# A change to a kernel

A Trainium2 kernel in raw Bass. Each change is traced through the code before it is run; then its result is given, and at the end why.

## The inputs

From the reference program:

~~~python
D_MODEL = 1024
BATCH = 1
SEQ = 256
DEPTH = 2
CTX_LEN = 256
GRID_W = 64
N_HEADS = 8
HEAD_DIM = 64
ATT_W = N_HEADS * HEAD_DIM
WIN_ROWS = 8
WIN_COLS = 16
HY_W = 512
HY_ORDER = 2
HY_SHORT = 3
HY_EMB = 33
HY_BANDS = (HY_EMB - 1) // 2
HY_FILT = 64
HY_DECAY_TARGET = 1e-2
HY_FAST_PCT = 0.3
HY_SLOW_PCT = 1.5
HY_MAX_DECAY = math.log(HY_DECAY_TARGET) / HY_FAST_PCT
HY_MIN_DECAY = math.log(HY_DECAY_TARGET) / HY_SLOW_PCT
HY_DECAY_SHIFT = 0.05
PROJ_W = 3 * ATT_W + 3 * HY_W + 2 * D_MODEL
D_FF = 2816
N_EXPERTS = 8
TOP_K = 2
N_DENSE = (DEPTH + 1) // 2
N_MOE = DEPTH // 2
N_MOD = 6
EPS = 1e-6
kernel_name = "hybrid_na_hyena_moe_dit_block"
_drawn_inputs = setup_inputs
def setup_inputs(seed: int = 0) -> dict:
    key = jax.random.key(seed)
    ks = jax.random.split(key, 32)
    f32 = jnp.float32
    def nrm(k, shape, s):
        return s * jax.random.normal(k, shape, f32)
    D = D_MODEL
    return {
        'x': nrm(ks[0], (BATCH, SEQ, D), 1.0),
        'c': nrm(ks[1], (BATCH, D), 1.0),
        'ctx': nrm(ks[2], (BATCH, CTX_LEN, D), 1.0),
        'c_ctx': nrm(ks[3], (D,), 1.0),
        'w_mod': nrm(ks[4], (DEPTH, D, N_MOD * D), 0.5 * D ** -0.5),
        'b_mod': nrm(ks[5], (DEPTH, N_MOD * D), 0.02),
        'norm1_g': 1.0 + nrm(ks[6], (DEPTH, D), 0.02),
        'norm2_g': 1.0 + nrm(ks[7], (DEPTH, D), 0.02),
        'w_in': nrm(ks[8], (DEPTH, D, PROJ_W), D ** -0.5),
        'rpb': nrm(ks[9], (DEPTH, N_HEADS, 2 * WIN_ROWS - 1, 2 * WIN_COLS - 1), 0.1),
        'hy_conv_w': nrm(ks[10], (DEPTH, HY_SHORT, 3 * HY_W), HY_SHORT ** -0.5),
        'hy_conv_b': nrm(ks[11], (DEPTH, 3 * HY_W), 0.02),
        'hy_w1': nrm(ks[12], (DEPTH, HY_EMB, HY_FILT), HY_EMB ** -0.5),
        'hy_b1': nrm(ks[13], (DEPTH, HY_FILT), 0.1),
        'hy_w2': nrm(ks[14], (DEPTH, HY_FILT, HY_FILT), HY_FILT ** -0.5),
        'hy_b2': nrm(ks[15], (DEPTH, HY_FILT), 0.1),
        'hy_w3': nrm(ks[16], (DEPTH, HY_FILT, HY_ORDER * HY_W), 0.05 * HY_FILT ** -0.5),
        'hy_freq': 1.0 + nrm(ks[17], (DEPTH, 2, HY_FILT), 0.02),
        'hy_bias': nrm(ks[18], (DEPTH, HY_ORDER, HY_W), 0.5),
        'w_pa': nrm(ks[19], (DEPTH, ATT_W, D), ATT_W ** -0.5),
        'w_pb': nrm(ks[20], (DEPTH, HY_W, D), HY_W ** -0.5),
        'w_o': nrm(ks[21], (DEPTH, D, D), D ** -0.5),
        'ffn_w1': nrm(ks[22], (N_DENSE, D, D_FF), D ** -0.5),
        'ffn_w3': nrm(ks[23], (N_DENSE, D, D_FF), D ** -0.5),
        'ffn_w2': nrm(ks[24], (N_DENSE, D_FF, D), D_FF ** -0.5),
        'moe_router': nrm(ks[25], (N_MOE, D, N_EXPERTS), D ** -0.5),
        'moe_w1': nrm(ks[26], (N_MOE, N_EXPERTS, D, D_FF), D ** -0.5),
        'moe_w3': nrm(ks[27], (N_MOE, N_EXPERTS, D, D_FF), D ** -0.5),
        'moe_w2': nrm(ks[28], (N_MOE, N_EXPERTS, D_FF, D), D_FF ** -0.5),
        'final_g': 1.0 + nrm(ks[29], (D,), 0.02),
    }
def setup_inputs(seed=0):
    import zlib
    import numpy as np
    out = dict(_drawn_inputs(seed))
    spreads = {}
    factors = {'norm1_g': 6.966,
     'norm2_g': 15.917,
     'rpb': 48.185,
     'hy_conv_b': 8.0,
     'hy_b1': 3.435,
     'hy_b2': 2.899,
     'hy_freq': 8.0,
     'final_g': 8.87}
    for name, (base, spread) in spreads.items():
        noise = np.random.default_rng([zlib.crc32(name.encode()), seed]).standard_normal(out[name].shape)
        drawn = base * np.exp(spread * noise) if base else spread * noise
        out[name] = __import__('jax').numpy.asarray(drawn.astype(out[name].dtype))
    for name, factor in factors.items():
        out[name] = (out[name] * factor).astype(out[name].dtype)
    return out
~~~

## The kernel

This version passes the check below. Parts that the changes do not touch are left out, as marked.

~~~python
import math
from contextlib import ExitStack
import numpy as np
import concourse.bass as bass
from concourse import mybir
F32 = mybir.dt.float32
R32 = mybir.dt.float32r
U32 = mybir.dt.uint32
ALU = mybir.AluOpType
ACT = mybir.ActivationFunctionType
AX = mybir.AxisListType.X
P = 128
D = 1024
DK = D // P
L = 256
TOK = 2 * L
PROJ = 5120
ATT_W, HY_W = 512, 512
# ... lines 19 to 28 left out
BINS = 128
HALF = 64
# ... lines 31 to 50 left out
SHIFT1, SCALE1, GATE1, SHIFT2, SCALE2, GATE2 = range(6)
CAP, GRP = 96, 32
ROUNDS = 3
FF_W = (256, 256, 192)
# ... lines 55 to 58 left out
GATHERS = ((0, 1), (2, 3, 4), (5, 6, 7))
# ... lines 60 to 63 left out
for e_ in range(8):
    SEQ += [(e_, "up1", 0), (e_, "up3", 0)] + [(e_ - 1, "down", 2)] * (e_ > 0)
    SEQ += [(e_, "up1", 1), (e_, "up3", 1), (e_, "down", 0), (e_, "up1", 2), (e_, "up3", 2), (e_, "down", 1)]
SEQ.append((7, "down", 2))
def units_of(kind, r):
    return 3 if kind == "down" and r == 2 else 4
FIRST = {s_: sum(units_of(*q_[1:]) for q_ in SEQ[:i_]) for i_, s_ in enumerate(SEQ)}
N_EXPERT_UNITS = sum(units_of(*q_[1:]) for q_ in SEQ)
def unit_bases():
    base, n = [{}, {}], 0
    for l in range(2):
        stages = [("u", U_U), ("qkv", QKV_U), ("merge", MERGE_U), ("wo", WO_U)]
        if l == 0:
            stages += [("up", UP_U), ("down", DOWN_U)]
# ... lines 78 to 81 left out
def build(nc, t, out):
    base, n_units = unit_bases()
    top = ExitStack()
    with top:
# ... lines 86 to 91 left out
        def part_of(name, spec=None, **sizes):
            a = SMALL_AT[name]
            ap = small[:, a:a + dict(SMALL)[name]]
            return ap.rearrange(spec, **sizes) if spec else ap
# ... lines 96 to 116 left out
        PS = top.enter_context(nc.psum_tensor("psum", [P, 8, 512], F32))
# ... lines 118 to 124 left out
        HH = sb(st, "h_hi", [P, DK, TOK], R32)
        HL = sb(st, "h_lo", [P, DK, TOK], R32)
        def place(name, kb, shape, dt=F32):
            with ExitStack() as here:
                if kb:
                    sb(here, "gap_" + name, [P, int(kb * 256)])
                return sb(here, name, shape, dt)
        spec = place("filter_spectra", 0, [BINS, 2, 5, HY_W])
        dftf = place("dft_forward", 20, [P, 2, 4 * BINS])
        dfti = place("dft_inverse", 24, [BINS, 3, L])
# ... lines 135 to 137 left out
        arg = place("sine_argument", 37, [P, 2, L])
        turns = place("sine_turns", 39, [P, L])
        spart = place("sine_part", 40, [P, L])
        act0 = place("filter_act0", 41, [P, L])
        mrow0 = place("first_rows", 42, [P, BLK])
# ... lines 143 to 149 stand in the diff
        fw3s = [fw3[:], mring[:, 0, 0:2 * HY_W].rearrange("p (o c) -> p o c", o=2)]
        mslots = [place("mod0_units_a", 84, [P, 2048]), place("mod0_units_b", 92, [P, 2048]),
                  place("mod0_units_c", 51, [P, 2048])]
        mslot1, mslot2 = place("mod0_units_d", 27, [P, 2048]), place("mod0_units_e", 59, [P, 2048])
        mslots_late = [place(f"mod0_units_late{n}", kb, [P, 2048]) for n, kb in enumerate((0, 8, 16, 28))]
        VT = place("tokens_major", 51, [P, 2, HY_W])
        Y = place("product_spectrum", 59, [BINS, 3, HY_W])
        pt = place("product_terms", 75, [BINS, 2, HY_W])
# ... lines 158 to 164 left out
        S = place("scores", 75, [P, 2, TOK])
# ... lines 166 to 224 left out
        evac = sem("evac")
# ... lines 226 to 234 left out
        f_pe, f_po, f_ac, f_dv = (sem("f_" + s) for s in ("pe", "po", "ac", "dv"))
# ... lines 236 to 259 left out
        z_d, z_yh, z_yl, z_c = (sem("z_" + s) for s in ("down", "yh", "yl", "copy"))
# ... lines 261 to 273 left out
        evb, n = [{}, {}], 0
        for l in range(2):
            n += 2 * (l == 0)
            for name, count in (("u", U_U), ("qkv", QKV_U), ("merge", 0), ("wo", WO_U)) + \
                    ((("up", 0), ("down", DK)) if l == 0 else ()):
                evb[l][name] = n
# ... lines 280 to 286 stand in the diff
        items_before = [0, 16, 32, 48, 56]
        def unit_at(g, e, kind, r):
            return N_EXPERT_UNITS * g + FIRST[e, kind, r]
        def done_at(g, e, kind, r):
            return unit_at(g, e, kind, r) + units_of(kind, r)
        def y_before(g, e):
# ... lines 293 to 307 left out
        def up_out(bank, w):
            return PS[:, bank:bank + 2, :].rearrange("p b (r f) -> p (b r) f", f=BLK)[:, 0:ROUNDS, 0:w]
        def part_out(bank, r, w):
            return PS[:, bank + r // 2, r % 2 * BLK:r % 2 * BLK + w]
        block = top.enter_context(nc.Block())
        @block.sync
        def _(sp):
# ... lines 315 to 326 left out
            for l in range(2):
                b = base[l]
                if l == 0:
# ... lines 330 to 334 left out
                    sp.dma_start(dftks[0][:], t["dftk"]).then_inc(tap_in[0], 16)
# ... lines 336 to 358 left out
                for first, gate, proj in ((0, OFF_GB, 4), (8, OFF_GA, 0)):
                    for i in range(4):
                        free(b["merge"] + first + 2 * i)
                        load(0, 0, raw[:, 0, :], unit(t["w_in"][l], gate // BLK + i))
                        free(b["merge"] + first + 2 * i + 1)
# ... lines 364 to 372 left out
                if l == 0:
# ... lines 374 to 377 left out
                    def down_loads(i):
                        for s in range(2):
                            free(b["down"] + 2 * i + s)
# ... lines 381 to 416 left out
        def _(pool):
# ... lines 418 to 436 left out
            for l in range(2):
                if l == 1:
                    load(decays[1][:], t["decay"], tap_in[1])
                    load(dftks[1][:], t["dftk"], tap_in[1])
                    pool.wait_ge(unit_done, base[0]["down"])
# ... lines 442 to 462 left out
        def _(act):
            A = nc.scalar.activation
            def hi(u, s, half, n=2048):
# ... lines 466 to 468 left out
                A(WH[:, s, 0:n], raw[:, s, 0:n], ACT.Copy).then_inc(hi_done, 1)
            def gate_hi(u, i, j):
# ... lines 471 to 476 left out
                A(to, of, ACT.Copy).then_inc(hi_done if j else half_hi, 1)
# ... lines 478 to 480 left out
            def norm_square(q, k):
                c0 = norm_c0[q]
                if q >= 4:
                    if k >= 4:
                        act.wait_ge(n_pe, 8 * q + k - 3)
                    A(last_square(k), X[:, k, L:TOK], ACT.Square).then_inc(n_sq, 1)
# ... lines 487 to 489 left out
                elif 8 * q + k >= 2:
                    act.wait_ge(n_pe, 8 * q + k - 1)
                slot = k % 2
                A(sq[:, slot, c0:TOK], X[:, k, c0:TOK], ACT.Square).then_inc(n_sq, 1)
            def root_table():
                A(unused[:], eps[:, 0:1], ACT.Sqrt)
            def norm_root(q):
                c0 = norm_c0[q]
                act.wait_ge(n_pe, 8 * q + 8)
                A(rs[:, c0:TOK], PS[:, 0 if q >= 4 else 7, c0:TOK], ACT.Sqrt, bias=eps[:, 0:1], scale=1.0 / D).then_inc(n_rt, 1)
            def norm_hi(q, shift, hh, first=0, count=2 * DK):
                mb = MCH * (q // 2) + shift * DK
                streams = range(1 if q == 3 else 0, 2)
                todo = [(k, s) for k in range(DK) for s in streams]
                for j in range(first, min(first + count, len(todo))):
                    k, s = todo[j]
                    it = items_before[q] + j
                    act.wait_ge(n_t, it + 1)
                    dst = hh[:, k, 0:L] if q == 3 else hh[:, k, s * L:(s + 1) * L]
# ... lines 509 to 516 stand in the diff
            def filter_sine(j):
                act.wait_ge(f_po, j + 1)
                A((act0, act1)[j][:], arg[:, j, :], ACT.Sin).then_inc(f_ac, 1)
            conv_items = 0
            att_n = att_q = 0
            for l in range(2):
                b = base[l]
                c0 = 0 if l == 0 else L
                if l == 0:
# ... lines 526 to 535 left out
                    act.wait_ge(setup_done, 3)
                    A(svec[:, :, 0:2], cvec, ACT.Silu).then_inc(s_ready, 1)
                    act.wait_ge(x_in[1], 16)
                    for k in range(4, 6):
                        norm_square(0, k)
                    filter_sine(1)
# ... lines 542 to 565 stand in the diff
                    act.wait_ge(unit_done, b["u"] + n + 1)
                    for j in range(2):
                        m = 2 * n + j
                        A((UV, *UX)[m // 4][:, m % 4, c0:TOK], PS[:, 2 * (n % 2) + j, c0:TOK], ACT.Identity,
                          bias=cb[:, l, m:m + 1], scale=cw[:, l, 1, m:m + 1]).then_inc(c_ac, 1)
                def qkv_hi(n):
# ... lines 572 to 576 left out
                for o in range(2):
                    for s in range(l, 2):
# ... lines 579 to 582 left out
                        for c in range(2):
                            last = A(VT[:, c, :], PS[:, 4 + c, :], ACT.Copy)
# ... lines 585 to 587 left out
                        if o == 1:
                            act.wait_ge(y_z, n + 1)
                            A(OHH[:, :, s * L:(s + 1) * L], zt[:, :, :], ACT.Copy).then_inc(y_hi, 1)
# ... lines 591 to 596 left out
                A(V[:, 2:4, :], PS[:, 2:4, :], ACT.Copy).then_inc(evac, 1)
# ... lines 598 to 601 left out
                def probs_out(m):
# ... lines 603 to 606 left out
                    A(PTS[n // 2 % 2][:, n % 2, 0:width], PS[:, 6, 0:width], ACT.Copy).then_inc(a_pt, 1)
                def heads_out(qc):
                    act.wait_ge(a_on, att_q + 1)
                    A(OAH[:, :, qc * P:(qc + 1) * P], ON[:].rearrange("p (c q) -> p c q", c=4),
                      ACT.Copy).then_inc(a_hi, 1)
                for m in range(len(steps) + 4):
# ... lines 613 to 616 left out
                    if r == sig_at and i < 4:
                        act.wait_ge(unit_done, b["merge"] + 2 * i + 1)
                        act.wait_ge(g_part, 4 * l + i)
                        A(sq[:, :, c0:TOK], PS[:, 0:2, c0:TOK], ACT.Tanh, scale=0.5).then_inc(g_sig, 1)
                    if m < len(steps):
                        n, width = att_n + m, TOK if steps[m][0] >= 2 else L
                        act.wait_ge(a_sc, n + 1)
                        A(S[:, n % 2, 0:width], S[:, n % 2, 0:width], ACT.Exp, bias=nmax[:, n % 32:n % 32 + 1],
# ... lines 625 to 634 left out
                for i in range(4):
# ... lines 636 to 644 left out
                    sg, bank = sgs[i % 2], 4 * (i % 2)
                    A(sg[:, :, c0:TOK], PS[:, bank:bank + 2, c0:TOK], ACT.Tanh, scale=0.5).then_inc(m_sig, 1)
                    merge_hi(8 + 2 * i + 3)
                    act.wait_ge(m_sum, 4 * l + i + 1)
                    A(MH[:, 2 * i:2 * i + 2, c0:TOK], sg[:, :, c0:TOK], ACT.Identity, scale=0.5).then_inc(m_hi, 1)
                act.wait_ge(n_lo, items_before[2 * l + 1])
                root_table()
                for n in range(WO_U):
                    if l == 0 or n < 2:
                        hi(b["wo"] + n + 2, n % 2, b["wo"] // 2 + (n + 2) // 2)
                    act.wait_ge(evac, evb[l]["wo"] + n + 1)
                    for k in range(2 * n, 2 * n + 2):
                        norm_square(2 * l + 1, k)
                norm_root(2 * l + 1)
                if l == 0:
                    norm_hi(1, SHIFT2, HH)
                    act.nop().then_inc(up_silu, 1)
                    with act.Fori(0, NB) as i:
# ... lines 663 to 665 left out
                        A(sq[:, :, :], PS[:, 0:2, :], ACT.Silu).then_inc(up_silu, 1)
                        ahead_loop(b["up"], i, 2, 1)
                        act.wait_ge(up_mid, i + 2)
                        A(MDH[:, bass.ds(2 * i, 2), :], sq[:, :, :], ACT.Copy).then_inc(up_hi, 1)
                    act.wait_ge(up_lo, NB + 1)
                    root_table()
                    for m in range(DK):
# ... lines 673 to 675 left out
                        act.wait_ge(evac, evb[0]["down"] + m + 1)
# ... lines 677 to 680 left out
            def tokens_hi(hf):
                for c in range(2):
                    act.wait_ge(h_tr, 2 * hf + c + 1)
                    A(HTH[:, c, hf * 512:(hf + 1) * 512], PS[:, HTB[2 * hf + c], :], ACT.Copy).then_inc(h_ev, 1)
# ... lines 685 to 687 left out
            A(gt[:, :, 1:2], gt[:, :, 0:1], ACT.Exp).then_inc(r_ev, 1)
            def experts(g):
                def gathered(i):
                    for j in range(0, GATHER_STEPS[i], 2):
                        act.wait_ge(g_pe, gather_steps_before(g, i) + j + 1)
                        A(*gather_out(i, j), ACT.Copy).then_inc(g_act, 1)
                def silu(e, r):
# ... lines 695 to 698 left out
                    A(sil[:, :, 0:FF_W[r]], up_out(0, FF_W[r]), ACT.Silu).then_inc(e_silu, 1)
                def turned(e, r):
                    n = ROUNDS * (NE * g + e) + r
                    act.wait_ge(e_tr, 2 * n + 1)
                    if r:
                        act.wait_ge(e_use, done_at(g, e, "down", r - 1))
                    elif e:
                        act.wait_ge(e_use, done_at(g, e - 1, "down", 2))
                    of = PS[:, 6, 0:ROUNDS * P].rearrange("p (r j) -> p r j", r=ROUNDS)
                    A(midT[:, 0:3, :], of[:, :, 0:CAP], ACT.Copy)
                    A(midT[:, 3, :].rearrange("p (r j) -> p r j", r=ROUNDS), of[:, :, CAP:P], ACT.Copy).then_inc(e_t0, 1)
                def product_out(e):
                    act.wait_ge(e_use, done_at(g, e, "down", 2))
# ... lines 712 to 715 left out
                    A(YO[0:CAP, 0:3 * BLK].rearrange("p (r f) -> p r f", r=3), up_out(4, BLK)[0:CAP], ACT.Copy).then_inc(e_y0, 1)
                def weighted(e):
# ... lines 718 to 722 left out
                    A(YH[0:CAP, :], YO[0:CAP, :], ACT.Identity, scale=wslot[0:CAP, e:e + 1]).then_inc(e_yh, 1)
                def last_weighted():
# ... lines 725 to 728 left out
                    A(YH[0:CAP, 0:2 * BLK], PS[0:CAP, 4, :], ACT.Identity, scale=w).then_inc(z_yh, 1)
                    act.wait_ge(e_use, done_at(g, e, "down", 2))
                    A(YH[0:CAP, 2 * BLK:3 * BLK], PS[0:CAP, 5, 0:BLK], ACT.Identity, scale=w).then_inc(z_yh, 1)
                    act.wait_ge(z_c, g + 1)
                    A(YH[0:CAP, 3 * BLK:D], YO[0:CAP, 3 * BLK:D], ACT.Identity, scale=w).then_inc(z_yh, 1)
                def scatter_turned():
                    for q in range(4):
                        act.wait_ge(p_tr, 4 * g + q + 1)
                        A(selT[0:CAP, 2 * q:2 * q + 2, :], PS[0:CAP, 6 + q % 2, :].rearrange("p (e t) -> p e t", e=2), ACT.Copy).then_inc(p_selT, 1)
                    act.wait_ge(p_wpe, g + 1)
                    A(wslot[0:CAP, :], PS[0:CAP, 7, 0:NE], ACT.Copy).then_inc(p_w, 1)
# ... lines 740 to 757 left out
            def last_norm(q, g):
# ... lines 759 to 761 left out
                norm_root(q)
# ... lines 763 to 770 left out
        def _(dve):
# ... lines 772 to 775 left out
            def sine_argument(j):
                dve.wait_ge(f_ac, 2 * j + 1)
# ... lines 778 to 787 left out
            def gate_lo(u, i, j):
# ... lines 789 to 792 left out
                low, of, high = (w.rearrange("p (k j f) -> p k j f", j=2, f=P)[:, :, j, :]
                                 for w in (WL[:, 0, :], raw[:, 0, :], WH[:, 0, :].bitcast(F32)))
                TT(low, of, high, ALU.subtract).then_inc(lo_done if j else half_lo, 1)
# ... lines 796 to 812 left out
            def norm_lo(q, shift, scale, hh, hl):
# ... lines 814 to 816 left out
                first = items_before[q]
                def low(j):
                    k, s = todo[j]
                    it = first + j
# ... lines 821 to 824 left out
                for j, (k, s) in enumerate(todo):
                    it = first + j
                    if j >= 2:
                        dve.wait_ge(n_hi if q == 3 else n_lo, it - 1)
                    STT(sq[:, it % 2, 0:L], X[:, k, s * L:(s + 1) * L], scale[:, k, s:s + 1],
                        rs[:, s * L:(s + 1) * L], ALU.mult, ALU.mult).then_inc(n_t, 1)
                    if j and q < 3:
                        low(j - 1)
                if q < 3:
                    low(len(todo) - 1)
# ... lines 835 to 837 left out
            dve.sem_inc(evac, 2)
            dve.wait_ge(setup_done, 3)
            conv_items = conv_c = 0
            att_n = att_q = 0
            for l in range(2):
                b = base[l]
# ... lines 844 to 850 stand in the diff
                            TT(tapss[l][:, o, pc, :], PS[:, 2 * l + 2 * o + pc, :], decays[l][:, pc, o, :],
                               ALU.mult).then_inc(f_dv, 1)
                def norm_scale(scale, which, g):
                    for s in range(2):
                        link(STT(scale[:, :, s], mod[:, MCH * l + which * DK:MCH * l + (which + 1) * DK, s], 1.0,
                                 g[:, l, :], ALU.add, ALU.mult))
# ... lines 857 to 873 left out
                norm_lo(2 * l, SHIFT1, na1, HH, HL)
                if l == 0:
                    lo(1, 1)
                for n in range(U_U):
# ... lines 878 to 888 left out
                    last.then_inc(evac, 1)
# ... lines 890 to 896 left out
                dve.wait_ge(evac, evb[l]["qkv"])
                def qk_out(n):
                    dve.wait_ge(unit_done, b["qkv"] + n + 1)
                    first = c0 if n < 2 else 0
                    V_.tensor_copy(QK[:, 2 * n:2 * n + 2, first:TOK],
                                   PS[:, 2 * (n % 2):2 * (n % 2) + 2, first:TOK]).then_inc(evac, 1)
                for o in range(2):
                    for s in range(l, 2):
                        n = conv_items
                        units = QK_AT[l][n - 4 * l]
                        F = spec[:, o]
# ... lines 908 to 942 left out
                def v_out(half):
                    dve.wait_ge(unit_done, b["qkv"] + QKV_U)
                    dve.wait_ge(y_lo, conv_c)
                    V_.tensor_copy(V[:, 2 * half:2 * half + 2, :], PS[:, 2 * half:2 * half + 2, :]).then_inc(evac, 1)
# ... lines 947 to 1004 left out
                for i in range(4):
                    u = b["merge"] + 8 + 2 * i
                    sg, bank = sgs[i % 2], 4 * (i % 2)
# ... lines 1008 to 1020 left out
                for n in range(WO_U):
# ... lines 1022 to 1028 left out
                    last.then_inc(evac, 1)
# ... lines 1030 to 1032 left out
                if l == 0:
# ... lines 1034 to 1047 left out
                    for m in range(DK):
# ... lines 1049 to 1055 left out
                        dve.wait_ge(unit_done, b["down"] + 2 * m + 2)
# ... lines 1057 to 1060 left out
                        last.then_inc(evac, 1)
# ... lines 1062 to 1106 left out
            def experts(g):
# ... lines 1108 to 1119 left out
                def turned(e, r):
                    n = ROUNDS * (NE * g + e) + r
                    dve.wait_ge(e_tr, 2 * n + 2)
                    if r:
                        dve.wait_ge(e_use, done_at(g, e, "down", r - 1))
                    elif e:
                        dve.wait_ge(e_use, done_at(g, e - 1, "down", 2))
# ... lines 1127 to 1132 left out
                def weighted(e):
                    dve.wait_ge(e_use, done_at(g, e, "down", 2))
# ... lines 1135 to 1151 left out
                def last_weighted():
                    e = NE - 1
                    w = wslot[0:CAP, e:e + 1]
                    def low(of, cols):
# ... lines 1156 to 1165 left out
                    dve.wait_ge(e_use, done_at(g, e, "down", 2))
# ... lines 1167 to 1213 left out
        def _(pe):
            MM, TR = nc.tensor.matmul, nc.tensor.transpose
            def mm3(o, wh, wl, xh, xl, first, last):
                MM(o, wh, xh, start=first, stop=False)
                MM(o, wh, xl, start=False, stop=False)
                return MM(o, wl, xh, start=False, stop=last)
# ... lines 1220 to 1231 left out
            def norm_sums(q, ks=range(DK)):
                c0 = norm_c0[q]
                for k in ks:
                    if k < pooled[q] - 1:
                        continue
                    if k == pooled[q] - 1:
                        pe.wait_ge(n_add, adds_before[q] + pooled[q] - 1)
                        MM(PS[:, 7, c0:TOK], ones[:], square_sum(q), start=True, stop=False).then_inc(n_pe, pooled[q])
                        continue
                    pe.wait_ge(n_sq, 8 * q + k + 1)
                    MM(PS[:, 0 if q >= 4 else 7, c0:TOK], ones[:], last_square(k) if q >= 4 else sq[:, k % 2, c0:TOK], start=k == 0, stop=k == DK - 1).then_inc(n_pe, 1)
            def mod_units(l, i):
# ... lines 1244 to 1246 left out
                for k in range(DK):
                    for n in range(MRING):
                        if k == 0 and (l, i) == (1, MTRIPS - 1):
                            pe.wait_ge(m2_in[n], 16)
                        elif k == 0 and l:
                            pe.wait_ge(m1_in[n], 16 * (i + 1))
                        elif k == 0 and i:
                            pe.wait_ge(m0_in[n], 16 * i)
                        elif k == 0:
                            pe.wait_ge(m_in[n], 16)
                        last = MM(mod_rows_out(l, i)[n * rows:(n + 1) * rows], svec[:, k, :],
# ... lines 1258 to 1267 left out
            def streamed(q, c0):
                per = (items_before[q + 1] - items_before[q]) // DK
                for k in range(DK):
                    pe.wait_ge(n_lo, items_before[q] + per * (k + 1))
                    for j in range(2):
                        last = mm3(PS[:, j, c0:TOK], WH[:, 0, cols(0, k, j)], WL[:, 0, cols(0, k, j)],
                                   HH[:, k, c0:TOK], HL[:, k, c0:TOK], k == 0, k == DK - 1)
                return last
            def hyena_inputs(l):
                for n in range(U_U):
                    ready(base[l]["u"] + n)
                    if n >= 2 or l:
                        pe.wait_ge(evac, evb[l]["u"] + n - 1)
                    if n == 0:
                        streamed(2 * l, L * l).then_inc(unit_done, 1)
                    else:
                        features(n % 2, 2 * (n % 2), L * l, HH, HL).then_inc(unit_done, 1)
                    if l == 0 and 1 <= n < LATE_TRIP - 1:
# ... lines 1286 to 1291 stand in the diff
                for o in range(2):
                    for pc in range(2):
# ... lines 1294 to 1300 stand in the diff
                        pe.wait_ge(f_dv, 4 * l + (4 if l else 2))
                    if l == 0 and q == 2:
                        pe.wait_ge(f_dv, 4)
                    if l and q == 2:
# ... lines 1305 to 1325 stand in the diff
            for l in range(2):
                last = MM(PS[64 * l:64 * l + 64, 6, 0:L], mlp[0:33, FW1_AT + 64 * l:FW1_AT + 64 * l + 64], pos, start=True, stop=True)
            last.then_inc(f_pe, 1)
            pe.wait_ge(setup_done, 3)
            norm_sums(0, range(2))
            pe.wait_ge(f_ac, 2)
            for l in range(2):
                r = slice(64 * l, 64 * l + 64)
                last = MM(PS[r, 6, 0:L], mlp[r, FW2_AT:FW2_AT + 64], act0[r, :], start=True, stop=True)
            last.then_inc(f_pe, 1)
            norm_sums(0, range(2, 6))
            pe.wait_ge(f_ac, 4)
            filter_taps(0)
            norm_sums(0, range(6, DK))
            filter_spectra(0, 0, 2)
            pe.wait_ge(s_ready, 1)
# ... lines 1342 to 1352 stand in the diff
                b = base[l]
                c0 = 0 if l == 0 else L
# ... lines 1355 to 1362 stand in the diff
                    first = c0 if n < 2 else 0
                    if j == 0:
                        ready(b["qkv"] + n)
                        pe.wait_ge(evac, evb[l]["qkv"] + n - 1)
                    for k in range(DK):
                        last = mm3(PS[:, 2 * (n % 2) + j, first:TOK], WH[:, n % 2, cols(n % 2, k, j)], WL[:, n % 2, cols(n % 2, k, j)],
                                   HH[:, k, first:TOK], HL[:, k, first:TOK], k == 0, k == DK - 1)
                    if j == 1:
                        last.then_inc(unit_done, 1)
                pe.wait_ge(evac, evb[l]["u"] + 2)
                for o in range(2):
                    for s in range(l, 2):
# ... lines 1375 to 1388 left out
                        for j in range(2):
                            for g in range(2):
                                f = slice((2 * j + g) * BINS, (2 * j + g + 1) * BINS)
                                for c in range(2):
                                    last = MM(PS[0:BINS, 6 - 2 * j + g, :], dftf[:, c, f], VT[:, c, :], start=c == 0, stop=c == 1)
# ... lines 1394 to 1396 left out
                        for ch in range(4):
                            for g in range(3):
                                last = MM(PS[:, 6 + ch // 2, (ch % 2) * L:(ch % 2 + 1) * L], Y[:, g, ch * P:(ch + 1) * P], dfti[:, g, :],
# ... lines 1400 to 1405 left out
                for n in range(4, QKV_U):
                    ready(b["qkv"] + n)
                    for tc in range(4):
                        if n == 4 and tc % 2 == 0:
                            pe.wait_ge(evac, evb[l]["qkv"] + 3 + tc // 2)
                        for q in range(4):
# ... lines 1412 to 1414 left out
                            MM(PS[:, tc, :], HH[:, k, x_], WH[:, n % 2, w], start=k == 0, stop=False)
                            MM(PS[:, tc, :], HL[:, k, x_], WH[:, n % 2, w], start=False, stop=False)
                            last = MM(PS[:, tc, :], HH[:, k, x_], WL[:, n % 2, w], start=False, stop=k == DK - 1)
# ... lines 1418 to 1421 left out
                def scores(m):
                    if att_n + m:
                        pe.wait_ge(a_sc, att_n + m)
                    for n in (att_n + m, att_n + m + 1):
# ... lines 1426 to 1428 left out
                        MM(PS[:, 4 + n % 2, 0:width], QK[r, h // 2, qc * P:(qc + 1) * P], QK[r, 4 + h // 2, 0:width],
# ... lines 1430 to 1439 left out
                def attend(m):
# ... lines 1441 to 1445 left out
                    for kc in range(nk):
                        for j in range(2):
                            last = MM(PS[j * HD:(j + 1) * HD, 7, h * HD:h * HD + P], V[:, kc, (h + j) * HD:(h + j + 1) * HD],
# ... lines 1449 to 1456 left out
                def gate_b(t_):
# ... lines 1458 to 1461 left out
                    if r == 0:
                        pe.wait_ge(g_sig, 4 * l + i)
                        if i == 0:
                            pe.wait_ge(evac, evb[l]["merge"])
# ... lines 1466 to 1519 left out
                for i in range(4):
                    u, bank = b["merge"] + 8 + 2 * i, 4 * (i % 2)
# ... lines 1522 to 1539 left out
                    features(1, bank + 2, c0, OAH, OAL, range(4)).then_inc(unit_done, 1)
                for n in range(WO_U):
                    ready(b["wo"] + n)
                    pe.wait_ge(evac, evb[l]["wo"] + n - 1)
# ... lines 1544 to 1556 left out
                if l == 0:
                    mod_units(0, LATE_TRIP)
                    ready(b["up"])
                    pe.wait_ge(evac, evb[0]["wo"] + WO_U)
                    streamed(1, 0).then_inc(unit_done, 1)
                    def up_second(i):
                        ready(b["up"] + 2 * i + 1)
                        pe.wait_ge(up_mid, i + 1)
                        features(1, 2, 0, HH, HL).then_inc(unit_done, 1)
                    up_second(0)
                    mod_turn(0, LATE_TRIP)
                    with pe.Fori(1, NB) as i:
                        ready(b["up"] + 2 * i)
                        pe.wait_ge(up_silu, i + 1)
                        features(0, 0, 0, HH, HL).then_inc(unit_done, 1)
                        up_second(i)
                    pe.wait_ge(up_silu, NB + 1)
                    for m in range(DK):
                        pe.wait_ge(evac, evb[l]["down"] + m - 1)
# ... lines 1576 to 1609 left out
            MM(PS[:, 5, NE:2 * NE], ones[:], msk[:, 0, :], start=False, stop=True, skip_group_check=True).then_inc(r_rank, 1)
            MM(PS[:, 4, 0:NE], ones[:], msk[:, 0, :], start=True, stop=False)
            MM(PS[:, 4, 0:NE], ones[:], msk[:, 1, :], start=False, stop=True).then_inc(r_cnt, 1)
            pe.wait_ge(h_ev, 2)
            pe.wait_ge(h_lo, 2)
            def experts(g):
                def gather(i):
                    first, n = GATHERS[i][0], len(GATHERS[i])
                    kp, before = DK // GATHER_STEPS[i], gather_steps_before(g, i)
                    for j in range(GATHER_STEPS[i]):
# ... lines 1620 to 1624 left out
                        elif i:
                            pe.wait_ge((e_t0, e_t1)[j % 2], ROUNDS * (NE * g + first - 1) + 2)
# ... lines 1627 to 1635 left out
                def up(e, kind, r):
                    n, m = unit_at(g, e, kind, r), ROUNDS * (NE * g + e) + r
                    w, bank = FF_W[r], (0, 2)[kind == "up3"]
# ... lines 1639 to 1656 left out
                def turn(e, r):
                    n = ROUNDS * (NE * g + e) + r
                    pe.wait_ge(e_mid, n + 1)
                    for h in range(2):
# ... lines 1661 to 1671 left out
                        else:
                            end, half = slice(P, FF_W[2]), P // 2
# ... lines 1674 to 1680 left out
                def down(e, r):
# ... lines 1682 to 1720 left out
                def scatter(e, rs_):
# ... lines 1722 to 1724 left out
                    for r in rs_:
# ... lines 1726 to 1729 left out
                        elif e < NE - 1:
                            pe.wait_ge(sc_ev, 4 * E + r - 1)
                        for j in range(2):
                            f = 2 * r + j
                            o = PS[:, scatter_bank(e, r), j * L:(j + 1) * L]
                            MM(o, YH[0:CAP, f * P:(f + 1) * P], selT[0:CAP, e, :], start=True, stop=False)
                            ins = MM(o, YL[0:CAP, f * P:(f + 1) * P], selT[0:CAP, e, :], start=False, stop=True)
                        ins.then_inc(sc_pe, 1)
                def scatter_turn():
# ... lines 1739 to 1749 left out
                    for e in range(NE):
                        for c in range(2):
                            ins = MM(PS[0:CAP, 7, e:e + 1], sel[:, c, e, :].bitcast(F32), wex[:, c, e:e + 1], start=c == 0, stop=c == 1)
# ... lines 1753 to 1759 left out
                for e in range(NE):
# ... lines 1761 to 1764 left out
                    if e:
                        down(e - 1, 2)
# ... lines 1767 to 1773 left out
                    down(e, 0)
# ... lines 1775 to 1781 left out
                    down(e, 1)
# ... lines 1783 to 1805 left out
def tables():
    pos = np.arange(L, dtype=np.float32)
    bands = np.linspace(1e-4, 15.0, 16, dtype=np.float32)
    ang = (np.float32(2.0 * math.pi / L) * pos[:, None] * bands[None, :]).astype(np.float32)
    feats = np.concatenate([(pos / (L - 1))[:, None], np.cos(ang), -np.sin(ang)], axis=-1)
# ... lines 1811 to 1813 left out
    nbins = NFFT // 2
    j = np.arange(L)[:, None].astype(np.float64)
    k = np.arange(nbins)[None, :]
    w = 2 * np.pi / NFFT
    re, im = np.cos(w * j * k), -np.sin(w * j * k)
# ... lines 1819 to 1829 stand in the diff
    iim = np.where(kk == 0, np.cos(np.pi * n), -2 * np.sin(w * kk * n)) / NFFT
    inv = np.concatenate([ire[low], iim[low], ire[high], iim[high]], axis=0).reshape(3, BINS, L)
    c = np.arange(P) % GRID
    start = np.clip(c - WIN // 2, 0, GRID - WIN)[:, None]
    col = np.arange(GRID)[None, :]
    mask = np.where((col >= start) & (col < start + WIN), 0.0, NEG)
    f = np.float32
    chunks = lambda a: np.ascontiguousarray(a.reshape(2, P, -1).transpose(1, 0, 2)).astype(f)
    return {
        "posT": np.ascontiguousarray(feats.T).astype(f),
        "decay": np.ascontiguousarray(decay.reshape(2, P, 2, HY_W).transpose(1, 0, 2, 3)).astype(f),
        "dftf": chunks(fwd), "dftk": chunks(fil),
# ... lines 1842 to 1844 left out
        "iota": np.tile(np.arange(ROUNDS * CAP, dtype=f), (P, 1)),
    }
def kernel(**inputs):
# ... lines 1848 to 1850 left out
    def features_first(v, lead):
        v = v.reshape(*v.shape[:-1], v.shape[-1] // P, P)
        return np.moveaxis(v, -1, 0)
    def neighbours(rpb):
        half, col = np.divmod(np.arange(P), GRID)
        row, key = np.divmod(np.arange(6 * GRID), GRID)
        away = np.clip(key[None, :] - col[:, None] + WIN - 1, 0, RPB_C - 1)
        return np.moveaxis(rpb[:, :, row[None, :] + 5 - half[:, None], away], 1, 2)
    def units(w, rows, cols):
        r, c = w.shape[-2] // (rows * P), w.shape[-1] // cols
        w = w.reshape(-1, r, rows, P, c, cols)
        return w.transpose(0, 4, 1, 3, 2, 5).reshape(-1, c * r, P, rows * cols)
    def expert_up(w, first, width):
        n = (w.shape[-1] - first) // width // 4 if width == BLK else 1
        w = w[:, :, first:first + 4 * n * width].reshape(NE, DK // 2, 2, P, n, 4, width)
        return w.transpose(0, 4, 1, 3, 2, 5, 6).reshape(NE, n * DK // 2, P, 8 * width)
    def expert_rest(w):
        wide = w[:, :, 8 * BLK:10 * BLK].reshape(NE, D, 4, P)
        tail = w[:, :, 10 * BLK:].reshape(NE, D, 4, P // 2)
        return expert_up(np.concatenate([wide, tail], axis=3).reshape(NE, D, 4 * FF_W[2]), 0, FF_W[2])
    def expert_down(w):
        w = w.reshape(NE, FK, P, D)
        order = [8 * r + 2 * c + h for r in range(2) for h in range(2) for c in range(4)] + list(range(16, FK))
        return w[:, order].reshape(NE, FK // 2, 2, P, D).transpose(0, 1, 3, 2, 4).reshape(NE, FK // 2, P, 2 * D)
    w_in = units(a["w_in"], DK, BLK).reshape(2, PROJ // BLK, P, 2048)
    w_in[:, 4:6] = units(a["w_in"][:, :, 2 * ATT_W:3 * ATT_W], 4, ATT_W).reshape(2, 2, P, 2048)
    tab = tables()
    arrays = {
        "x_all": np.concatenate([a["ctx"][0], a["x"][0]]).T.reshape(DK, P, TOK).transpose(1, 0, 2),
        "small": np.concatenate([v.reshape(P, -1) for v in (
# ... lines 1881 to 1884 left out
            np.moveaxis(a["moe_router"][0].reshape(DK, P, NE), 1, 0))], axis=1).astype(np.float32),
        "mlp": np.concatenate([np.pad(tab["posT"], ((0, P - 33), (0, 0))),
                               np.pad(np.concatenate(list(a["hy_w1"]), axis=1), ((0, P - 33), (0, 0))),
                               a["hy_w2"].reshape(P, 64),
                               np.stack([a["hy_b1"], a["hy_freq"][:, 0], a["hy_b2"], a["hy_freq"][:, 1]], axis=-1).reshape(P, 4)],
                              axis=1),
        "w_mod": units(a["w_mod"], DK, BLK), "w_in": w_in, "rpb": neighbours(a["rpb"]),
        "hy_w3": a["hy_w3"].reshape(P, 2, HY_W),
        "w_o": units(a["w_o"], DK, BLK), "w_pab": units(np.concatenate([a["w_pa"], a["w_pb"]], axis=2), 4, BLK),
# ... lines 1894 to 1907 left out
~~~

## The check

Each version is built for the chip and then run in the instruction-level simulator with its race detector on. The run must end, and the outputs must be finite and agree with the reference within bounds. A version can fail by a data race, a semaphore race, a deadlock, NaN or inf, wrong values, a read of memory that it has not written, or a refusal by the build. The simulator fills memory that was never written with NaN and refuses most reads of bytes that still belong to an earlier tile.

## Change 1, to the kernel above

~~~diff
--- before.py
+++ after.py
@@ -143,7 +143,7 @@
         def mod_rows(l, i):
             return mrow if l or 2 <= i < LATE_TRIP else mrow0[:]
         decays = [place("decay0", 59, [P, 2, 2, HY_W]), place("decay1", 88, [P, 2, 2, HY_W])]
-        dftks = [place("dft_filter0", 79, [P, 2, 9 * HALF]), place("dft_filter1", 96, [P, 2, 9 * HALF])]
+        dftks = [place("dft_filter0", 79, [P, 2, 7 * HALF]), place("dft_filter1", 96, [P, 2, 7 * HALF])]
         taps = place("filter_taps", 67, [P, 2, 2, HY_W])
         tapss = [taps[:], decays[1][:].rearrange("p c o w -> p o c w")]
         fw3 = place("filter_w3", 75, [P, 2, HY_W])
@@ -280,7 +280,7 @@
                 n += count
         att_steps = [[(qc, h) for qc in range(2 * l, 4) for h in range(HEADS)] for l in range(2)]
         def spectrum_bank(l, q):
-            return (q + 2) % 8 if l else (0, 1, 2, 3, 6, 7)[q % 6]
+            return q + 2 if l else (0, 1, 2, 3, 6, 7)[q]
         norm_c0 = [0, 0, 0, L, L, L]
         pooled = [0, 6, 6, 6, 0, 0]
         adds_before = [sum(c - 1 for c in pooled[:q] if c) for q in range(6)]
@@ -509,8 +509,21 @@
                     A(dst, sq[:, it % 2, 0:L], ACT.Identity,
                       bias=mod[:, mb + k, s:s + 1]).then_inc(n_hi, 1)
             def spectrum_out(l, q):
-                act.wait_ge(f_pe, 11 * l + 4 + q)
-                A(spec[:, q // 5, q % 5, :], PS[:, spectrum_bank(l, q), :], ACT.Copy).then_inc(f_ac, 1)
+                act.wait_ge(f_pe, 7 * l + 4 + q)
+                o, g = q // 3, q % 3
+                bins = PS[:, spectrum_bank(l, q), :]
+                if g == 0:
+                    A(spec[:, o, 0, :], bins, ACT.Copy)
+                    A(spec[:, o, 2, :], bins, ACT.Copy).then_inc(f_ac, 1)
+                elif g == 1:
+                    A(spec[:, o, 1, :], bins, ACT.Identity, scale=dftks[l][:, 0, 6 * HALF:6 * HALF + 1])
+                    act.wait_ge(f_ac, 6 * l + 4 + q)
+                    A(spec[0:1, o, 2, :], bins[0:1, :], ACT.Copy).then_inc(f_ac, 1)
+                else:
+                    A(spec[0:HALF, o, 3, :], bins[0:HALF, :], ACT.Copy)
+                    A(spec[HALF:BINS, o, 3, :], bins[0:HALF, :], ACT.Copy)
+                    A(spec[0:HALF, o, 4, :], bins[HALF:BINS, :], ACT.Copy, scale=-1.0)
+                    A(spec[HALF:BINS, o, 4, :], bins[HALF:BINS, :], ACT.Copy).then_inc(f_ac, 1)
             def filter_arg(j):
                 act.wait_ge(f_pe, j + 1)
                 A(arg[:, j, :], PS[:, 6, 0:L], ACT.Identity, bias=mlp[:, FB_AT + 2 * j:FB_AT + 2 * j + 1]).then_inc(f_ac, 1)
@@ -542,24 +555,23 @@
                     for k in range(6, DK):
                         norm_square(0, k)
                     norm_root(0)
-                    for q in range(5):
+                    for q in range(4):
                         spectrum_out(0, q)
                     hi(0, 0, 0)
-                    for q in range(5, 7):
-                        spectrum_out(0, q)
+                    early = 4
+                else:
+                    spectrum_out(l, 0)
+                    norm_root(2)
+                    for q in range(1, 3):
+                        spectrum_out(l, q)
+                    early = 3
+                for q in range(early, 6):
+                    norm_hi(2 * l, SHIFT1, HH, 2 * (q - early), 2)
+                    spectrum_out(l, q)
+                norm_hi(2 * l, SHIFT1, HH, 2 * (6 - early), 6)
+                if l == 0:
                     hi(1, 1, 0)
-                    early = 7
-                else:
-                    for q in range(2):
-                        spectrum_out(l, q)
-                    norm_root(2)
-                    for q in range(2, 5):
-                        spectrum_out(l, q)
-                    early = 5
-                for q in range(early, 10):
-                    spectrum_out(l, q)
-                    norm_hi(2 * l, SHIFT1, HH, 2 * (q - early), 2)
-                norm_hi(2 * l, SHIFT1, HH, 2 * (10 - early))
+                norm_hi(2 * l, SHIFT1, HH, 2 * (9 - early))
                 for n in range(U_U):
                     u = b["u"] + n + 2
                     hi(u, n % 2, u // 2)
@@ -844,7 +856,7 @@
                 c0 = 0 if l == 0 else L
                 ns = 2 - l
                 def decayed(l):
-                    dve.wait_ge(f_pe, 11 * l + 3)
+                    dve.wait_ge(f_pe, 7 * l + 3)
                     dve.wait_ge(tap_in[l], 16 * 3)
                     for o in range(2):
                         for pc in range(2):
@@ -1286,6 +1298,8 @@
                         mod_turn(0, 1 + n)
                     if l == 0 and n < LATE_TRIP - 2:
                         mod_units(0, 2 + n)
+                    if n == 0:
+                        pe.wait_ge(f_ac, 4 + 6 * l + 4 - 2 * l)
             def filter_taps(l):
                 pe.wait_ge(tap_in[l], 16 * 3)
                 r = slice(64 * l, 64 * l + 64)
@@ -1294,7 +1308,7 @@
                         last = MM(PS[:, 2 * l + 2 * o + pc, :], act1[r, pc * P:(pc + 1) * P], fw3s[l][r, o, :],
                                   start=True, stop=True)
                 last.then_inc(f_pe, 1)
-            def filter_spectra(l, first=0, end=10):
+            def filter_spectra(l, first=0, end=6):
                 for q in range(first, end):
                     bank = spectrum_bank(l, q)
                     if q == 0:
@@ -1305,21 +1319,10 @@
                         norm_sums(2, [DK - 1])
                     if bank == 7:
                         pe.wait_ge(n_rt, 2 * l + 1)
-                    if l and q == 6:
-                        pe.wait_ge(evac, evb[0]["down"] + DK)
-                    reuse = 8 if l else 6
-                    if q >= reuse:
-                        pe.wait_ge(f_ac, 10 * l + 5 + q - reuse)
-                    o, g = q // 5, q % 5
+                    o, g = q // 3, q % 3
                     for c in range(2):
-                        if g == 3:
-                            for h in range(2):
-                                last = MM(PS[h * HALF:(h + 1) * HALF, bank, :], dftks[l][:, c, 6 * HALF:7 * HALF], tapss[l][:, o, c, :],
-                                          start=c == 0, stop=c == 1)
-                        else:
-                            f = 7 * HALF if g == 4 else g * BINS
-                            last = MM(PS[:, bank, :], dftks[l][:, c, f:f + BINS], tapss[l][:, o, c, :],
-                                      start=c == 0, stop=c == 1)
+                        last = MM(PS[:, bank, :], dftks[l][:, c, g * BINS:(g + 1) * BINS], tapss[l][:, o, c, :],
+                                  start=c == 0, stop=c == 1)
                     last.then_inc(f_pe, 1)
             pe.wait_ge(mlp_in, 16)
             pos = mlp[0:33, POS_AT:POS_AT + L]
@@ -1342,11 +1345,10 @@
             mod_units(0, 0)
             filter_spectra(0, 2, 3)
             mod_turn(0, 0)
-            filter_spectra(0, 3, 6)
             mod_units(0, 1)
-            filter_spectra(0, 6, 7)
+            filter_spectra(0, 3, 4)
             mod_turn(0, 1)
-            filter_spectra(0, 7)
+            filter_spectra(0, 4)
             conv_items = 0
             att_n = att_q = 0
             for l in range(2):
@@ -1355,8 +1357,10 @@
                 pe.wait_ge(md_out, MTRIPS * 2 - 1 if l else 2)
                 if l:
                     filter_spectra(l)
-                pe.wait_ge(f_ac, 10 * l + 14)
+                if l == 0:
+                    pe.wait_ge(f_ac, 4 + 2)
                 hyena_inputs(l)
+                pe.wait_ge(f_ac, 4 + 6 * (l + 1))
                 pe.wait_ge(dft_in, 16 * 2 * (l + 1))
                 pe.wait_ge(md_out, MTRIPS * 2 - 1 if l else LATE_TRIP)
                 def qk_half(n, j):
@@ -1819,11 +1823,10 @@
     nyq = np.cos(np.pi * j[:, 0])
     imn = im.copy()
     imn[:, 0] = nyq
-    ren = re[:, :BINS].copy()
-    ren[:, 0] = nyq
     low, high = slice(0, BINS), slice(BINS, nbins)
     fwd = np.concatenate([re[:, low], imn[:, low], re[:, high], im[:, high], im[:, high], re[:, high]], axis=1)
-    fil = np.concatenate([re[:, low], (im * (k > 0))[:, low], ren, re[:, high], -im[:, high], im[:, high]], axis=1)
+    past_dc = np.repeat(np.arange(L) > 0, HALF).reshape(L, HALF)
+    fil = np.concatenate([re[:, low], imn[:, low], re[:, high], im[:, high], past_dc], axis=1)
     n = (np.arange(L) + L // 2)[None, :]
     kk = np.arange(nbins)[:, None]
     ire = np.where(kk == 0, 1.0, 2 * np.cos(w * kk * n)) / NFFT
~~~

### Trace

1. The hunks in order.
 - `dftks`: free size 9*HALF to 7*HALF per chunk, same offsets (79 and 96 KiB).
 - `spectrum_bank`: modulo dropped; l=0 gives 0,1,2,3,6,7 and l=1 gives 2 to 7.
 - `spectrum_out`: f_pe base 7*l; one spectrum group feeds several `spec` planes; ACT reads `dftks` as a scale and waits on f_ac.
 - ACT order: 6 spectra per layer, `norm_hi` pieces interleaved, `hi(1,1,0)` later.
 - `decayed`: f_pe threshold 7*l+3.
 - `hyena_inputs`: new f_ac wait after n=0.
 - `filter_spectra`: 6 groups; waits on evac and on bank reuse removed.
 - PE prologue order changed.
 - PE loop: f_ac 6 before `hyena_inputs` for l=0, f_ac 4+6(l+1) after it.
 - `tables`: `fil` rebuilt with `past_dc`.

2. Table and shape. NFFT/2 is 192 bins, so low is 128 columns and high is 64. The new `fil` has 128+128+64+64+64 = 448 = 7*64 columns, and `chunks` gives [P, 2, 448], which matches the tile. Group g reads columns g*128 to (g+1)*128: re low, imn low, then re high with im high. `past_dc` starts at column 384 = 6*HALF. `np.repeat(np.arange(L) > 0, HALF).reshape(L, HALF)` makes row j constant j>0, so chunk 0 holds 0 on partition 0 and 1 on partitions 1 to 127. The bool array becomes float in the concatenation. The mask lines up with bin = partition.

3. Are the five planes the same as before?
 - Plane 0 is re low.
 - Plane 1 was im*(k>0); now it is imn times the mask. Row 0, the finite Nyquist value, becomes 0, as im at k=0 was.
 - Plane 2 was re with Nyquist in row 0; now it is a copy of re, then `spec[0:1, o, 2, :]` takes row 0 of imn, which is `nyq`.
 - Plane 3 was re high in both halves; both copies take bins[0:64].
 - Plane 4 was [-im high, im high], since the old block at 7*HALF held `-im` and then `im`. The new writes give -bins[64:128] on partitions 0 to 63 and +bins[64:128] above.
 All planes match.

4. Operand legality. All outputs are in SBUF, the PSUM reads are fp32, and starts are at partitions 0 or 64 with 64 or fewer partitions where a shift occurs. A pointer scale with `ACT.Identity` is the form already used with `wslot`. `ACT.Copy` with scale=-1.0 is an immediate; the Trainium skill's ScalarE page gives func(scale*in+bias) and lists multiplying by a constant on this engine. The skill says only that Copy gets special operand handling, which does not contradict it. No refusal is visible.

5. Is the row-0 overwrite of plane 2 ordered after the full write? The plane-2 copy in g=0 carries f_ac. After the 4 initial increments, group q of layer l leaves f_ac at 4+6l+q+1. For q=1, l=0 the wait is 5, reached by q=0. For q=4, l=0 it is 8, reached by q=3. For q=4, l=1 it is 14, reached by q=3 (4+6+4). That closes the write-after-write with a real completion.

6. f_pe counts. The two MLP stages give 2, taps(0) gives 3, the six spectra give 4 to 9, taps(1) gives 10, and its spectra give 11 to 16. `decayed(1)` waits 10 and `spectrum_out(1,0)` waits 11. For l=0 the waits run from 4 to 9. All agree.

7. Tap readiness. Groups 0 to 2 need o=0: f_dv 2 at q=0. Groups 3 to 5 need o=1: f_dv 4 at q=2. Layer 1 waits f_dv 8 at q=0, which also frees tap banks 2 to 5. ACT's read of `dftks[l]` follows f_pe, and PE passed `tap_in[l]` at 48 before raising it, so the mask has landed.

8. Bank waits, layer 0. Unit 0 writes banks 0 and 1; PE waits f_ac 6, so q=0 and q=1 are out. After n=0 the wait is 4+0+4-0 = 8, so q=2 and q=3 (banks 2 and 3) are out before unit 1. Bank 7 for q=5 still waits n_rt 1, and bank 6 was drained before f_ac 4.

9. `mod_units(0, 2)` is issued before the f_ac 8 wait, and its bank is in omitted lines. Could it hit bank 6 or 7 while q=4 or q=5 is unread? `streamed(0, 0)` first waits n_lo up to 16. ACT issues `norm_hi` items 4 onward only after `spectrum_out(0,5)`, and `n_lo` is the DVE residual against that high part. The wait inside `low` is omitted, but the residual needs the high value. ScalarE is strict FIFO, so by the end of unit 0 all six spectra have been read, whichever bank is used.

10. Bank waits, layer 1. Spectra use 2 to 7 with no reuse. The old q=6 wait on evac down+DK is gone, while unit 0 waits only evac down+DK-1 and writes banks 0 and 1. Can it overwrite the last down result? At q==2 PE runs `norm_sums(2, [DK - 1])`, which waits n_sq 24. ACT raised that after `act.wait_ge(evac, evb[0]["down"] + m + 1)` with m=7, meaning all 8. The removed wait is thus implied before `streamed`. After n=0 the wait is 4+6+4-2 = 12, so q=0 and q=1 (banks 2 and 3) are out before unit 1. Bank 7 for q=5 waits n_rt 3, which is `norm_root(2)`.

11. Deadlock, layer 0. ACT does q=0 to 3, `hi(0,0,0)`, items 0-1, q=4, items 2-3, q=5. Items need DVE n_t and so the modulation from `mod_turn(0, 1)`. PE issues that before q=4 and waits on no later spectrum. Then come items 4 to 9, `hi(1,1,0)`, and 10 to 15: all 16 once. `hi` calls keep their order. DVE runs `lo(1, 1)` only after `norm_lo`, and unit 0 does not need it.

12. Deadlock, layer 1. ACT does q=0, then `norm_root(2)` on n_pe 24, supplied at PE's q==2, which depends on no spectrum readout. Then q=1, 2, items 0-1, q=3, items 2-3, q=4, items 4-5, q=5, then 6 to 11 and 12 to 15. PE's q=5 needs only n_rt 3. md_out is waited before the spectra, so modulation is ready. No cycle.

13. Reordered prologue. `mod_units(0, 1)` now precedes q=3. Its banks cannot be 0 to 3, 6 or 7, because in the passing code those held spectra around it. No conflict arises from the move.

14. Readers of `spec` and reuse of `dftks`. PE waits f_ac 10 or 16 after `hyena_inputs`, before the convolution products. Unit 0 completion already implies the spectra, by step 9, so a later writer behind unit_done also follows ACT's mask read. In layer 1, plane 2 is now written before `norm_root(2)`, but ACT had passed evac down+8 by then. Some aliasing placements and DMA waits are omitted; no printed one conflicts.

15. Weighing. Values, counts and item ranges all close. The riskiest new access is unit 0 of layer 1 writing banks 0 and 1 without the removed evac wait; it is closed by `norm_sums(2, [DK - 1])` through n_sq 24. The other one, the row-0 overwrite, is closed by `act.wait_ge(f_ac, 6 * l + 4 + q)`. The remaining doubt is a stale count in an omitted line. The forecast is a pass.

Verdict before the run: it passes the check (chance of passing: 84 in 100).

### Result

The version passed the check. It also gave the right result on a Trainium2 chip.

## Why change 1 passed

A near version failed with a data race:

~~~text
RaceCondition: Single-core race (core 0)
WRITE(filter_spectra) without proper synchronization with prior op WRITE(filter_spectra) which is Activation instruction #15, but this WRITE is only synchronized with Activation instructions through #13.
Prior Instruction I-2168 : ACT Activation wait:S[f_pe]>=4 out=[dt.float32@filter_spectra_set+1024:[[5120, 128], [1, 512]]] in=[dt.float32@psum_set:[[4096, 128], [1, 512]], 0, 1, 0] func=ActivationFunctionType.Copy 
Current Instruction I-2172 : ACT Activation out=[dt.float32@filter_spectra_set+1024:[[5120, 1], [1, 512]]] in=[dt.float32@psum_set+512:[[4096, 1], [1, 512]], 0, 1, 0] func=ActivationFunctionType.Copy  update:S[f_ac]++1
~~~

From that version to this one:

~~~diff
--- before.py
+++ after.py
@@ -514,8 +514,9 @@
                 bins = PS[:, spectrum_bank(l, q), :]
                 if g == 0:
-                    A(spec[:, o, 2, :], bins, ACT.Copy)
-                    A(spec[:, o, 0, :], bins, ACT.Copy).then_inc(f_ac, 1)
+                    A(spec[:, o, 0, :], bins, ACT.Copy)
+                    A(spec[:, o, 2, :], bins, ACT.Copy).then_inc(f_ac, 1)
                 elif g == 1:
                     A(spec[:, o, 1, :], bins, ACT.Identity, scale=dftks[l][:, 0, 6 * HALF:6 * HALF + 1])
+                    act.wait_ge(f_ac, 6 * l + 4 + q)
                     A(spec[0:1, o, 2, :], bins[0:1, :], ACT.Copy).then_inc(f_ac, 1)
                 else:
~~~

The easiest place to break was row 0 of plane 2 in `spec`, which two ScalarE instructions write. Group g=0 writes all 128 partitions with `A(spec[:, o, 2, :], bins, ACT.Copy).then_inc(f_ac, 1)`. Group g=1 then writes `spec[0:1, o, 2, :]`.

Between them stands `act.wait_ge(f_ac, 6 * l + 4 + q)`. Four increments precede the spectra and each group adds one, so q=1 of layer 0 waits for 5, which group 0 supplies. The other waits are 8, 11 and 14, supplied by the group before each.

The near version had no such wait and its increment sat on the plane 0 copy. Its message names exactly this pair: I-2168, a write at +1024 over 128 partitions with `wait:S[f_pe]>=4`, and I-2172, a one-partition write at +1024. The second was ordered only after Activation #13, while the first is #15. Whether moving the increment was needed as well as the wait is not run.

The rule comes from the message: queue order on ScalarE does not order two writes of the same bytes; a completion wait or an explicit drain must. The Trainium skill calls the ScalarE queue strict FIFO, yet on its VectorE page says same-engine read-after-write needs a semaphore. It does not state the write-after-write case. The near version on a chip is not run.

The trace in hindsight. Step 5 decided it: it asked about the row-0 overwrite and recounted the wait as 5, 8 and 14, each met by the preceding group. The near version's message confirms that this was the live hazard. Steps 9, 10, 13 and 14 lean on left-out lines: the wait inside `low`, the place of the last squares after the `evac` wait, and the banks of `mod_units`, which step 13 infers from the earlier order. The simulator run reported no fault from these on its schedule, and the chip result was right. The same runs settle the operand doubt of step 4, a Copy with `scale=-1.0`, and the stale-count doubt of step 15.

To carry over. When a change makes one ScalarE instruction overwrite part of what an earlier one wrote, look for a wait on an increment that proves the earlier write complete, and recount its threshold for every layer and group.
